# A change to a kernel

A Trainium2 kernel in Tile. Each change is traced through the code before it is run; then its result is given, and at the end why.

## The inputs

From the reference program:

~~~python
D_MODEL = 1024
BATCH = 1
SEQ = 1024
DEPTH = 1
GRID_W = 64
CTX_LEN = 256
A_HEAD_DIM = 64
A_HEADS = D_MODEL // A_HEAD_DIM
A_WIDTH = A_HEADS * A_HEAD_DIM
A_DECAY_LORA = 64
A_ICLR_LORA = 64
A_CONV = 3
R_QK_DIM = 256
R_HEADS = D_MODEL // R_QK_DIM
R_V_DIM = 2 * R_QK_DIM
R_QK_WIDTH = R_HEADS * R_QK_DIM
R_V_WIDTH = R_HEADS * R_V_DIM
R_CHUNK = 128
ROPE_BASE = 10000.0
NORM_EPS = 1e-6
A_GN_EPS = 64e-5
R_GN_EPS = 1e-5
L2_EPS = 1e-12
IN_SIZES = (3 * A_WIDTH, A_WIDTH, 2 * A_DECAY_LORA, 2 * A_ICLR_LORA,
            R_QK_WIDTH, R_QK_WIDTH, R_V_WIDTH, R_V_WIDTH, D_MODEL, D_MODEL)
N_IN = sum(IN_SIZES)
kernel_name = 'hybrid_rwkv7_retention_prefix_block'
_first_inputs = setup_inputs
_narrow_inputs = setup_inputs
~~~

The reference program's inputs, by name, type and shape:

~~~text
x: float32 [1, 1024, 1024]
c: float32 [1, 1024]
ctx: float32 [1, 256, 1024]
c_ctx: float32 [1024]
norm_w: float32 [1, 1024]
ada_w: float32 [1, 1024, 3072]
ada_b: float32 [1, 3072]
w_in: float32 [1, 1024, 12544]
a_conv: float32 [1, 3, 3072]
a_w_up: float32 [1, 2, 64, 1024]
a_w0: float32 [1, 2, 1024]
a_a_up: float32 [1, 2, 64, 1024]
a_a0: float32 [1, 2, 1024]
a_k_k: float32 [1, 1024]
a_k_a: float32 [1, 1024]
a_r_k: float32 [1, 16, 64]
a_ln_w: float32 [1, 1024]
a_ln_b: float32 [1, 1024]
a_w_out: float32 [1, 1024, 1024]
r_decay: float32 [1, 2, 4]
r_ln_w: float32 [1, 2048]
r_ln_b: float32 [1, 2048]
r_w_out: float32 [1, 2048, 1024]
w_out: float32 [1, 1024, 1024]
final_norm_w: float32 [1024]
~~~

## The kernel

This version passes the check below. Parts that the changes do not touch are left out, as marked.

~~~python
import math
from contextlib import ExitStack
import numpy as np
import concourse.bass as bass
from concourse import mybir
F32 = mybir.dt.float32
F32R = mybir.dt.float32r
AF = mybir.ActivationFunctionType
ALU = mybir.AluOpType
PSUM = bass.MemoryType.PSUM
DRAM = bass.MemoryType.DRAM
P = 128
D = 1024
KT = 8
CTX = 256
LAT = 1024
T = CTX + LAT
NPAIR = 8
C = 64
NU = T // C
NCU = CTX // C
# ... lines 22 to 32 left out
XB = 14
# ... lines 34 to 36 left out
WR, WH, AR = 3, 5, 2
RES = 4
MUE = 1
VAE = 0
SSE = 0
BNE = 0
TAIL = 0
# ... lines 44 to 52 stand in the diff
PV_KK, PV_KA, PV_RK, PV_LW, PV_LB, PV_RLW, PV_RLB = 152, 160, 168, 176, 184, 192, 208
NPV = 224
BLOCKS = ((0, 256), (256, 512), (768, 512))
LBLOCKS = BLOCKS[1:]
def constants():
    f = np.float32
    ident = np.eye(P, dtype=f)
# ... lines 60 to 100 left out
        "w_in": tiles(g["w_in"][0]),
# ... lines 102 to 111 left out
class Kern:
    def __init__(self, nc, tc, ins, out):
        self.nc, self.tc, self.ins, self.out = nc, tc, ins, out
# ... lines 115 to 117 left out
    def nm(self, s):
        self.n += 1
        return f"{s}_{self.n}"
    def run(self, upto=9):
        nc, tc, ins = self.nc, self.tc, self.ins
        with ExitStack() as ctx:
# ... lines 124 to 144 left out
            self.vtD = dr("vtD", [NPAIR, 2, 2, C, NU, C])
            self.scD = dr("scD", [NPAIR, P, 2, C])
            self.gD = dr("gD", [NPAIR, P, LAT])
            self.bonD = dr("bonD", [NPAIR, P, LAT])
            self.oD = dr("oD", [NPAIR, P, LAT])
            self.qD = dr("qD", [RH, P, 2, LAT])
            self.kD = dr("kD", [RH, P, 2, T])
            self.vD = dr("vD", [RH, T, 512])
            self.grD = dr("grD", [16, P, LAT])
            self.gateD = dr("gateD", [1, D])
            self.maD = dr("maD", [8, P, LAT])
            self.mbD = dr("mbD", [8, P, LAT])
# ... lines 157 to 164 stand in the diff
                    if upto >= 1:
                        self.phase1a(wp, gps)
                if upto >= 2:
                    self.phase1b()
            if upto >= 4:
# ... lines 170 to 175 stand in the diff
        (eng or nc.vector).tensor_tensor(lo, src, hi.bitcast(F32), op=ALU.subtract)
    def head_sums(self, acc, x, hl, eng=None):
        hi, lo = hl
        self.split(hi, lo, x, eng)
        self.nc.tensor.matmul(acc, self.ones, hi, start=True, stop=False)
        self.nc.tensor.matmul(acc, self.ones, lo, start=False, stop=True)
    def phase0(self, gps):
        nc, tc, ins, pv = self.nc, self.tc, self.ins, self.pv
        with tc.tile_pool(name="p0", bufs=1) as p0, tc.tile_pool(name="p0x", bufs=3) as px, \
                tc.tile_pool(name="p0ps", bufs=2, space=PSUM) as pt, \
                tc.tile_pool(name="p0pa", bufs=1, space=PSUM) as pa:
            xnt = p0.tile([P, KT, T], F32, name="xnt")
# ... lines 188 to 216 left out
            def load_ada(g, half):
                aws.append([px.tile([P, D], F32, tag="x", name=f"aw{g}{half}{i}", bufs=XB) for i in range(2)])
                src = ins["ada_ss"][g, half].rearrange("p (i a) s c -> i p (a s c)", i=2)
                for i, w in enumerate(aws[-1]):
                    nc.sync.dma_start(w, src[i])
            def turn(t):
                if SC[t] == "a":
                    nc.scalar.mul(xs[t], xs[t], ss[:, t:t + 1])
                else:
                    nc.vector.tensor_scalar(xs[t], xs[t], ss[:, t:t + 1], None, op0=ALU.mult)
                for hh in range(2):
                    tp = (pt if hh else gps).tile([P, 4, P], F32, tag="tp" if hh else "gm", name=f"tp{t}{hh}")
                    for k in range(4):
                        self.pin(nc.tensor.transpose(tp[:, k, :], xs[t][:, (4 * hh + k) * P:(4 * hh + k + 1) * P], self.ident))
                    (nc.scalar.copy if hh != FL else nc.vector.tensor_copy)(xnt[:, 4 * hh:4 * hh + 4, t * P:(t + 1) * P], tp)
            def ada(g, half):
                aw = aws.pop(0)
                for q in range(4):
                    self.mm(pr[32 * q:32 * q + 2, :], sil[:, 4 * half + q, :], aw[q // 2][:, 512 * (q % 2):512 * (q % 2) + 512],
                            start=(half == 0), stop=(half == 1))
                if not half:
                    return
                adr = px.tile([P, 512], F32, tag="adr", name=f"adr{g}", bufs=1)
                nc.scalar.copy(adr, pr)
                mp = pa.tile([P, 2, 2, 2], F32, name=f"mod_ps{g}", tag="mod_ps")
                for j in range(4):
                    nc.tensor.matmul(mp[:, j // 2, j % 2, :], adr[:, P * j:P * j + P], self.mask[:, 3 * C + 2:3 * C + 4],
                                     start=True, stop=True)
                m = mod[:, :, 2 * g:2 * g + 2, :]
                for i in range(2):
# ... lines 247 to 259 stand in the diff
            for i, n in enumerate(TURNS):
                for _ in range(n):
                    turn(t)
                    t += 1
                if i < 6:
                    load_ada(1 + i // 2, i % 2)
                ada(i // 2, i % 2)
# ... lines 267 to 269 left out
    def load_w(self, ct, pool):
        nc = self.nc
        raw = pool.tile([P, KT, P], F32, tag="wraw", name=f"wr{ct}", bufs=1)
        nc.sync.dma_start(raw, self.ins["w_in"][ct])
        hi = pool.tile([P, KT, P], F32R, tag="whi", name=f"wh{ct}", bufs=2)
        lo = pool.tile([P, KT, P], F32R, tag="wlo", name=f"wl{ct}", bufs=2)
        self.split(hi, lo, raw)
        return hi, lo
    def gemm(self, ct, blocks, pool, ps, evac):
        nc = self.nc
        hi, lo = self.load_w(ct, pool)
# ... lines 281 to 289 stand in the diff
        with ExitStack() as c:
            l1 = c.enter_context(tc.tile_pool(name="lora", bufs=1, reuse_waits="tile"))
            self.sa = c.enter_context(tc.tile_pool(name="sta", bufs=1, reuse_waits="tile"))
            self.aps = c.enter_context(tc.tile_pool(name="aps", bufs=3, space=PSUM, reuse_waits="tile"))
            self.tps = c.enter_context(tc.tile_pool(name="tps", bufs=1, space=PSUM, reuse_waits="tile"))
            self.scanm = l1.tile([P, NU // 2 * (C + 1)], F32, name="scanm")
            nc.gpsimd.memset(self.scanm, 1.0)
# ... lines 297 to 303 left out
            for w, fn in ((0, AF.Tanh), (1, AF.Copy)):
                full = self.slot("lf")
                self.gemm(32 + w, BLOCKS, wp, gps, lambda t0, n, a: nc.scalar.activation(full[:, t0:t0 + n], a, fn))
                hi, lo = self.slot("lh", F32R)[:, :T], self.slot("ll", F32R)[:, :T]
                self.split(hi, lo, full[:, :T])
                for d in range(2):
                    rows = slice(64 * d, 64 * d + 64)
                    nc.gpsimd.tensor_copy(self.lx[w][d][0:64], hi[rows])
                    nc.gpsimd.tensor_copy(self.lx[w][d][64:128], lo[rows])
            fill = []
            sp = self.sa
            for h in range(RH):
                for part in range(2):
                    fill.append(lambda h=h, part=part: self.rope_proj(
                        34 + 2 * h + part, self.qD[h][:, part, :], part, 160, False, wp, gps, sp))
                    fill.append(lambda h=h, part=part: self.rope_proj(
                        42 + 2 * h + part, self.kD[h][:, part, :], part, 0, True, wp, gps, sp))
            late = [(82 + i, self.maD[i]) for i in range(8)], [(90 + i, self.mbD[i]) for i in range(8)]
            for ct, dst in [x for y in zip(*late) for x in y][16 - self.early:]:
                fill.append(lambda ct=ct, dst=dst: self.gate_proj(ct, dst, False, wp, gps, sp))
            fill.reverse()
            total, calls = len(fill), [0]
            def spread():
                calls[0] += 1
                while fill and total - len(fill) < (total - RES) * calls[0] // (6 * NPAIR):
                    fill.pop()()
            self.filler_tile = spread
            bonus = lambda: None
# ... lines 332 to 339 stand in the diff
    def conv_proj(self, ct, wi, lat_only, wp, gps, name):
        nc, pv = self.nc, self.pv
        xp = self.slot("xp")
        nc.gpsimd.memset(xp[:, 257:259], 0.0)
        nc.gpsimd.memset(xp[:, 1283:1284], 0.0)
        if not lat_only:
            nc.gpsimd.memset(xp[:, 0:1], 0.0)
        off = lambda t0: 1 + t0 + (2 if t0 >= CTX else 0)
        self.gemm(ct, LBLOCKS if lat_only else BLOCKS, wp, gps,
                  lambda t0, n, a: nc.scalar.copy(xp[:, off(t0):off(t0) + n], a))
# ... lines 350 to 357 left out
    def stage_a(self, p, wp, gps, bonus):
        nc, pv = self.nc, self.pv
        col = lambda base: pv[:, base + p:base + p + 1]
        ur = self.sa.tile([P, 2, 2, P], F32, tag="st", name=self.nm("ur"), bufs=3)
        nc.sync.dma_start(ur, self.ins["lup"][p])
        uh = self.l1.tile([P, 2, 2, P], F32R, tag="uph", name=self.nm("uph"), bufs=1)
        ul = self.upl
        nc.scalar.copy(uh, ur)
        nc.vector.tensor_tensor(ul[0:64], ur[0:64], uh[0:64].bitcast(F32), op=ALU.subtract)
        self.up = uh, ul
# ... lines 368 to 374 left out
        hi, lo, rn = self.slot("sh", F32R), self.slot("sl", F32R), self.slot("rn")
        for (t0, n) in BLOCKS:
# ... lines 377 to 383 left out
        for d in range(2):
            src = vc
            if d == 1:
                src = self.slot("vr")
# ... lines 388 to 410 left out
        def bonus():
            bon, hi, lo = self.slot("bon"), self.slot("bh", F32R), self.slot("bl", F32R)
            for b in range(2):
                a = self.aps.tile([P, 512], F32, tag="a", name=self.nm("bon"))
                c = slice(512 * b, 512 * b + 512)
                self.head_sums(a, kds[:, CTX:][:, c], (hi[:, c], lo[:, c]), BNE and nc.gpsimd)
                nc.vector.scalar_tensor_tensor(bon[:, 512 * b:512 * b + 512], a, 0.5, vc[:, CTX + 512 * b:CTX + 512 * b + 512],
                                               op0=ALU.mult, op1=ALU.mult)
            nc.gpsimd.dma_start(self.bonD[p], bon[:, :LAT])
        return bonus
    def lora(self, z, w, d, t0, n):
        (uh, ul), x = self.up, self.lx[w][d]
        self.nc.tensor.matmul(z, uh[:, w, d, :], x[:, t0:t0 + n], start=True, stop=False)
        self.nc.tensor.matmul(z, ul[:, w, d, :], x[:, t0:t0 + n], start=False, stop=True)
    def stage_a_dir(self, p, d, kc, kk, rc, kds):
# ... lines 426 to 436 left out
        for (t0, n) in BLOCKS:
# ... lines 438 to 443 left out
            if d == 1:
                dst = dst[:, ::-1, ::-1]
# ... lines 446 to 450 left out
        for half in (cs[:, :NU // 2 * (C + 1)], cs[:, NU // 2 * (C + 1):]):
            nc.vector.tensor_tensor_scan(half, self.scanm, half, 0.0, op0=ALU.mult, op1=ALU.add)
        pe = self.slot("pe")
        nc.scalar.activation(pe, cs, AF.Exp, scale=-CDEC)
# ... lines 455 to 467 left out
        for (u0, u1) in segs:
# ... lines 469 to 488 left out
    def mm(self, *a, **k):
        return self.pin(self.nc.tensor.matmul(*a, **k))
# ... lines 491 to 494 left out
    def late(self, ins, lead=None):
        last = self.leads[lead] if lead else self.last_pe
        if last is not None:
            self.tc.add_manual_dep(ins.ins, last, mybir.DependencyInfo(
                mybir.DependencyClass.NoSync, mybir.DependencyReason.DATA), reason="order of the engine")
        return ins
    def load(self, dst, src):
        return self.late(self.nc.sync.dma_start(dst, src), "s")
    def lead(self, name, ins):
        self.leads[name] = ins.ins.name
        return ins
    def phase1b(self):
        nc, tc = self.nc, self.tc
        pool = lambda name, **k: tc.tile_pool(name=name, bufs=1, reuse_waits="tile", **k)
        with ExitStack() as c:
            self.rw = c.enter_context(pool("rw", side="right"))
# ... lines 511 to 517 stand in the diff
            gates = [(1, x) for x in gates[:len(gates) - self.early]]
            self.last_pe = None
# ... lines 520 to 541 stand in the diff
        self.debt += min(us, self.left)
        while self.debt > 0:
            t = next(self.work, None)
            if t is None:
                break
            self.debt -= t
            self.left -= t
    def load_job(self, size, ct, out):
        nc = self.nc
        hi, lo = [self.wp.tile([P, size, KT, P], F32R, tag=t, name=self.nm(t), bufs=2) for t in ("whi", "wlo")]
        out += [hi, lo]
        raws = {}
# ... lines 554 to 568 stand in the diff
        for _ in self.load_job(jobs[0][0], jobs[0][1][0], cur):
            pass
        for n, (size, col) in enumerate(jobs):
            hi, lo = cur
            cur = []
            more = self.load_job(jobs[n + 1][0], jobs[n + 1][1][0], cur) if n + 1 < len(jobs) else iter(())
            if size == 2:
                steps, every = self.v_proj(col[1], hi, lo), 27
            else:
                steps, every = self.gate_late(col[1], col[2], hi[:, 0], lo[:, 0], self.nc.gpsimd if n + LASTJ >= len(jobs) else None), 11
            for i, us in enumerate(steps):
                if i % every == 0:
                    next(more, None)
                yield us
            for _ in more:
                pass
    def gate_late(self, dst, silu, hi, lo, eng):
        nc = self.nc
# ... lines 587 to 597 stand in the diff
        nc = self.nc
        st = sp.tile([P, 512], F32, tag="st", name=self.nm("gp"), bufs=2 + (sp is self.sa))
        late = self.late if sp is not self.sa else lambda ins, lead: ins
        late(nc.scalar.activation(st, acc, AF.Tanh, scale=0.5), "a")
        if silu:
            late(nc.vector.scalar_tensor_tensor(st, st, 1.0, acc, op0=ALU.add, op1=ALU.mult), "v")
        (eng or nc.sync).dma_start(dst, st)
    def gate_proj(self, ct, dst, silu, wp, gps, sp):
        self.gemm(ct, LBLOCKS, wp, gps,
                  lambda t0, n, a: self.gate_out(a, dst[:, t0 - CTX:t0 - CTX + n], silu, sp))
    def v_proj(self, dst, hi, lo):
        nc = self.nc
# ... lines 610 to 624 stand in the diff
            nc.sync.dma_start(dst[t * P:(t + 2) * P, :].rearrange("(i q) c -> q i c", q=P), st)
    def rope_proj(self, ct, dst, part, ro, with_ctx, wp, gps, sp):
        nc = self.nc
        if part == 0:
            tab = lambda o, b: self.rope[:, ro + o + 8 * b:ro + o + 8 * b + 8].rearrange(
                "p (r o) -> p r o", o=1).broadcast_to([P, 8, 64])
# ... lines 631 to 635 left out
        def evac(t0, n, a):
            st = sp.tile([P, 512], F32, tag="st", name=self.nm("rp"), bufs=3)[:, :n]
# ... lines 638 to 652 left out
    def ada_gate(self, ps):
        nc, ins = self.nc, self.ins
# ... lines 655 to 659 left out
        yield
        for q in range(2):
            cols = slice(512 * q, 512 * q + 512)
            row = tile("ma", 2)
            self.load(row[0:1], ins["ada_row"][:, cols])
            acc = ps.tile([P, 512], F32, tag="ps", name=self.nm("gacc"), bufs=2)
            for k in range(KT):
                aw = tile("raw", WR)
                self.load(aw, ins["ada_g"][k, :, cols])
                nc.tensor.matmul(acc[0:1], sil[:, k:k + 1], aw, start=(k == 0), stop=(k == KT - 1))
            nc.vector.tensor_tensor(row[0:1], acc[0:1], row[0:1], op=ALU.add)
            nc.vector.tensor_scalar(row[0:1], row[0:1], 0.5, None, op0=ALU.mult)
# ... lines 672 to 691 stand in the diff
    def drain(self):
        for _ in self.inv:
            pass
    def load_k(self, dst, p, d, u0, rows=slice(0, P)):
        if u0 < NCU:
            self.nc.sync.dma_start(dst, self.kcD[p, d, rows].rearrange("p (u j) -> p u j", j=C))
# ... lines 698 to 726 stand in the diff
                for r in (0, 32):
                    rs = slice(b + r, b + r + 32)
                    self.late(nc.scalar.mul(dt[rs, 4 * q:4 * q + 8, :], pa[rs, :, r:r + 32], 0.5), "a")
# ... lines 730 to 742 stand in the diff
            t3 = tmp[:, :n * m].rearrange("p (a b) -> p a b", b=m)
# ... lines 744 to 767 stand in the diff
                    self.mm(pi[b + 32:b + 64, l, :], t[b:b + 32, l, 32:64], tnq[b:b + 32, l, :], start=True, stop=True)
            for b in (0, 64):
                self.late(nc.scalar.mul(t[b + 32:b + 64, :, 0:32], pi[b + 32:b + 64], -1.0), "a")
            yield
            pi = self.pA.tile([P, 16, 32], F32, tag="A", name=self.nm("I"))
            for l in range(16):
# ... lines 774 to 783 stand in the diff
        ka = rw.tile([P, 3, 4, C], F32, tag="ka", name=self.nm("ka"), bufs=4)
        if d is not None:
            nc.sync.dma_start(bk, self.bkD[p, d][:, u0:u0 + 4, :])
            for h, ch, va in self.HEADS:
                self.load_k(ka[ch, 2 * h], p, d, u0, ch)
            scale = self.pc[:, p, d, u0:u0 + 4].rearrange("q (u o) -> q u o", o=1)
            return bk, ka, scale, True
        two = lambda t: t.rearrange("q (d u) c -> q d u c", d=2)
        nc.sync.dma_start(two(bk), self.bkD[p].rearrange("d q u c -> q d u c")[:, :, u0:u0 + 2, :])
        o = C * (u0 - NCU)
        kr = lambda rows, a: self.krD[p, :, rows, a, o:o + 2 * C].rearrange("d q j -> q d j")
        pair = lambda t: t.rearrange("q (d u) c -> q d (u c)", d=2)
        for h, ch, va in self.HEADS:
            nc.sync.dma_start(pair(ka[ch, 2 * h]), kr(ch, 0))
        nc.sync.dma_start(pair(ka[:, 1]), kr(slice(0, P), 1))
        scale = self.pc[:, p, :, u0:u0 + 2].rearrange("q d (u o) -> q d u o", o=1)
        return bk, ka, scale, False
    def chunk_mats(self, loads):
        nc, rw = self.nc, self.rw
        bk, ka, scale, ctx = loads
        aa = None
        strict = lambda va: self.mask[va, 2 * C:3 * C].rearrange("p (o c) -> p o c", o=1).broadcast_to([64, 4, C])
        if ctx:
            pk = self.pA.tile([P, 4, C], F32, tag="A", name=self.nm("A"))
            for i in range(4):
                for h, ch, va in self.HEADS:
                    self.mm(pk[va, i, :], bk[ch, i, C - C * h:2 * C - C * h], ka[ch, 2 * h, i, :], start=True, stop=True)
            for h, ch, va in self.HEADS:
                nc.vector.tensor_tensor(ka[va, 2 * h], pk[va], strict(va), op=ALU.mult)
            nc.gpsimd.tensor_tensor(bk, bk, scale.broadcast_to([P, 4, 2 * C]), op=ALU.mult)
        else:
            aa = self.wp.tile([P, 2, 4, C], F32, tag="aa", name=self.nm("aa"), bufs=4)
            pas = [self.pA.tile([P, 4, 2, C], F32, tag="A", name=self.nm("A")) for _ in range(2)]
            for i in range(4):
                for h, ch, va in self.HEADS:
                    self.mm(pas[h][:, i], bk[ch, i, :], ka[ch, h:h + 2, i, :], start=True, stop=True)
            for h, ch, va in self.HEADS:
                pa = pas[h]
                m = self.mask[:, C * h:C * h + C].rearrange("p (o c) -> p o c", o=1).broadcast_to([P, 4, C])
                nc.vector.tensor_tensor(ka[va, 2 * h], pa[va, :, h], strict(va), op=ALU.mult)
                nc.vector.tensor_tensor(aa[:, h], pa[:, :, 1 - h], m, op=ALU.mult)
            b4 = bk.rearrange("q (d u) c -> q d u c", d=2)
            nc.gpsimd.tensor_tensor(b4, b4, scale.broadcast_to([P, 2, 2, 2 * C]), op=ALU.mult)
        bt = rw.tile([P, 4, 2 * C], F32, tag="bt", name=self.nm("bt"), bufs=4)
        return ka, aa, bt, bk
# ... lines 829 to 831 left out
        pt = self.pA.tile([P, 4, 2 * C], F32, tag="A", name=self.nm("bt"))
# ... lines 833 to 836 left out
    def chain_step(self, chains, sv, uv, pcs, extra, new=None, out=None):
        nc, rw = self.nc, self.rw
        px = self.pC.tile([P, 4, C], F32, tag="C", name=self.nm("X"))
        for ci, (ka, rho, aa, bt, t2) in enumerate(chains):
# ... lines 841 to 845 left out
        if new is not None:
            sp = rw.tile([P, 4, C], F32, tag="sp", name=self.nm("sp"), bufs=1)
            for h, ch, va in self.HEADS:
                nc.gpsimd.tensor_tensor(sp[ch], sv[ch, h], pcs[ch].broadcast_to([64, 4, C]), op=ALU.mult)
        extra[0]()
        self.gap()
        pu = self.pC.tile([P, 4, C], F32, tag="C", name=self.nm("U"))
        for ci, (ka, rho, aa, bt, t2) in enumerate(chains):
            for h, ch, va in self.HEADS:
                self.mm(pu[ch, ci, :], t2[ch], xs[ch, ci, :], start=True, stop=True)
            if out is not None:
                po, first, last = out
                for h, ch, va in self.HEADS:
# ... lines 859 to 865 stand in the diff
            ps = self.pC.tile([P, 4, C], F32, tag="C", name=self.nm("S"))
            for ci, (ka, rho, aa, bt, t2) in enumerate(chains):
                for h, ch, va in self.HEADS:
                    self.mm(ps[ch, ci, :], bt[:, C * h:C * h + C], uv[:, h, ci, :], start=True, stop=True)
            with self.tc.high_priority(offset=URGENT):
                for h, ch, va in self.HEADS:
                    self.lead("v", nc.vector.tensor_tensor(new[h], ps[ch], sp[ch], op=ALU.add))
        if out is not None:
            for ci, (ka, rho, aa, bt, t2) in enumerate(chains):
                for h, ch, va in self.HEADS:
                    self.mm(po(va, ci), uv[:, h, ci, :], aa[:, h, :], start=False, stop=(last and ci == 3), skip_group_check=True)
        extra[2]()
        self.gap()
    def step_inv(self):
        next(self.inv, None)
    def chain_ctx(self, pd, t2):
        nc, rw = self.nc, self.rw
        new = lambda tag: rw.tile([P, 2, 4, C], F32, tag=tag, name=self.nm(tag), bufs=2)
        p0 = pd[0][0]
        def values(s):
            vals[s] = new("sv"), new("uv")
            for t in vals[s]:
                for h, ch, va in self.HEADS:
                    src = self.vtD[p0:p0 + 2, :, h, :, s, :].rearrange("p d q c -> q p d c")
                    nc.sync.dma_start(t[va, h].rearrange("q (p d) c -> q p d c", d=2), src)
        vals = {}
        mats, ld = [], None
        for x in pd + [None]:
# ... lines 894 to 901 left out
            ld = nx
        self.fill(2.0)
        self.chunk_turn(mats[-1])
        for h, ch, va in self.HEADS:
            nc.gpsimd.memset(vals[0][0][ch, h], 0.0)
        for s in range(4):
            sv, uv = vals[s]
            chains = [(ka[:, :, s], None, None, bt[:, s], t2[:, 4 * ci + s, :]) for ci, (ka, aa, bt, bk) in enumerate(mats)]
            pcs = self.pc[:, p0:p0 + 2, :, s:s + 1].rearrange("q p d o -> q (p d) o")
            if s < 3:
                values(s + 1)
                dst = [vals[s + 1][0][ch, h] for h, ch, va in self.HEADS]
            else:
                end = rw.tile([P, 4, C], F32, tag="xs", name=self.nm("send"), bufs=1)
                dst = [end[ch] for h, ch, va in self.HEADS]
# ... lines 917 to 955 stand in the diff
            nxt = []
# ... lines 957 to 974 stand in the diff
                if i == 1:
                    def last():
# ... lines 977 to 986 stand in the diff
                for a in range(2):
                    for h, ch, va in self.HEADS:
                        (nc.sync if more else nc.gpsimd).dma_start(self.oD[2 * pp + a, ch], oT[va, a])
    def put(self, po, oT, g):
        nc = self.nc
        f = oT[:, :, P * g:P * g + P]
        r = oT[:, :, LAT - P * g - P:LAT - P * g][:, :, ::-1]
        for d, o in enumerate((f, r)):
            src = po.rearrange("p (a d) u c -> p a d (u c)", d=2)[:, :, d]
            if g < 4:
                nc.scalar.copy(o, src)
            else:
                nc.vector.tensor_tensor(o, src, o, op=ALU.add)
    def phase2(self):
        nc, tc = self.nc, self.tc
        with ExitStack() as c:
            pool = lambda name, **k: tc.tile_pool(name=name, bufs=1, reuse_waits="tile", **k)
# ... lines 1004 to 1017 left out
    def weights(self, src):
        raw, hi, lo = [self.wp.tile(list(src.shape), dt, tag=tag, name=self.nm(tag), bufs=bufs) for tag, dt, bufs in
# ... lines 1020 to 1023 left out
    def act(self, src, k, t0, tag, pool=None):
# ... lines 1025 to 1029 left out
    def prod(self, acc, w, a, first, last):
        hi, lo = w
# ... lines 1032 to 1036 left out
    def out_a(self, ps):
        nc = self.nc
        for t0 in (0, 512):
# ... lines 1040 to 1042 left out
            for m in range(8):
                pa = ps.tile([P, 512], F32, tag="ps", name=self.nm("ya"), bufs=2)
# ... lines 1045 to 1056 left out
        parts = lambda: [self.wp.tile([P, 512], F32R, tag=t, name=self.nm(t), bufs=b) for t, b in (("hi", WH), ("lo", WH))]
# ... lines 1058 to 1064 left out
        nc.scalar.activation(sq, pq, AF.Ln, bias=self.eps[:, 1:2], scale=1.0 / 64)
        nc.scalar.activation(sq, sq, AF.Exp, scale=-0.5)
        nc.vector.tensor_tensor(x, x, sq, op=ALU.mult)
        nc.vector.tensor_scalar(x, x, col(PV_LW), col(PV_LB), op0=ALU.mult, op1=ALU.add)
        for src, op in ((self.bonD, ALU.add), (self.gD, ALU.mult)):
# ... lines 1070 to 1076 left out
        nc, ins = self.nc, self.ins
# ... lines 1078 to 1088 left out
        nc.scalar.activation(flat(self.cd), flat(self.lg), AF.Exp, scale=float(P))
# ... lines 1090 to 1092 left out
        nc, re, ins = self.nc, self.re, self.ins
        one = lambda name, shape: re.tile(shape, F32, name=name)
        for tag, shape, bufs, dt in (("s1", [P, 2, 512], S1, F32), ("s0", [P, 2, 512], S0, F32), ("on", [P, 512], ON, F32),
                                     ("qd", [P, 2, P], 2, F32), ("rs", [P, 2, 256], RS, F32), ("vr", [P, 512], VR, F32)):
            self.rt(tag, shape, bufs, dt)
        dist, io = one("dist", [P, 4, P]), one("io", [P, 2, P])
        self.tails, self.loads = [], 0
# ... lines 1100 to 1107 left out
    def rt(self, tag, shape, bufs, dt=F32):
# ... lines 1109 to 1151 left out
        mm = self.nc.tensor.matmul
# ... lines 1153 to 1171 left out
        kt = self.ret_load(self.kD[h], 0)
# ... lines 1173 to 1219 left out
        on = self.rt("on", [P, 512], ON)
        st = self.rt("bst", [P, 6], 4)
# ... lines 1222 to 1242 left out
        nc, ins = self.nc, self.ins
# ... lines 1244 to 1249 left out
        for t0 in (0, 512):
# ... lines 1251 to 1275 left out
                def part(t, g):
                    if g not in w:
                        w[g] = self.weights(ins["wo"][:, g:g + 2, cols])
                    hi, lo = w[g]
                    for k in range(2):
                        ah, al = [mg[g + k][:, i, P * t:P * t + P] for i in range(2)]
                        nc.tensor.matmul(accs[t], ah, hi[:, k], start=(g + k == 0), stop=False)
                        nc.tensor.matmul(accs[t], ah, lo[:, k], start=False, stop=False)
                        nc.tensor.matmul(accs[t], al, hi[:, k], start=False, stop=(g + k == 7))
# ... lines 1285 to 1307 left out
def kernel(**inputs):
# ... lines 1309 to 1313 left out
    ins = {k[3:]: nc.dram_tensor(k, v.shape, F32, kind="ExternalInput").ap() for k, v in arrays.items()}
# ... lines 1315 to 1319 left out
~~~

## The check

Each version is built for the chip and then run in the instruction-level simulator with its race detector on. The run must end, and the outputs must be finite and agree with the reference within bounds. A version can fail by a data race, a semaphore race, a deadlock, NaN or inf, wrong values, a read of memory that it has not written, or a refusal by the build. The simulator fills memory that was never written with NaN and refuses most reads of bytes that still belong to an earlier tile. Tile gives a tile its slot at its first write; tiles of one tag take their slots in the order in which the code first writes them, while other ready work may be reordered; a deadlock over slots is found when the kernel is built. The race detector takes semaphore waits and drains, with what follows from them, as order. Queue order serves between TensorE's matmuls and transposes, except in the row-tile case below; on another engine it does not order a compute instruction's write after an earlier compute instruction's read, whatever the distance. It also counts as data races, when nothing orders them, two engines on one PSUM bank and 32-partition quadrant, reads included; two matmuls from different row tiles of one tiling mode into one bank and quadrant; and two Pool instructions in which different Q7 cores both read or both write the same 16 partitions, the cores being counted from each operand's start partition. A wait on an engine's compute instruction covers its earlier compute instructions. Most reads of SBUF or PSUM bytes last written under another tensor's name are refused, padding included.

## Change 1, to the kernel above

~~~diff
--- before.py
+++ after.py
@@ -44,9 +44,11 @@
 SLOTS = 11
 MF = 2.0
 HEAD = 2.6
+HOLD = 8.0
 FIRSTL = 14
 LASTJ = 2
 VEC = 2.2
+TV = 0.62
 HEAD_FILL = 28.0
 URGENT = 3000
 PV_C, PV_CC, PV_NW, PV_AB, PV_CV, PV_W0, PV_A0 = 0, 8, 16, 24, 48, 120, 136
@@ -157,8 +159,11 @@
             self.orD = dr("orD", [16, P, LAT])
             with ExitStack() as c1:
                 up = c1.enter_context(tc.tile_pool(name="u", bufs=1))
-                self.uh = [up.tile([P, T], F32R, name=f"uh{k}") for k in range(KT)]
-                self.ul = [up.tile([P, T], F32R, name=f"ul{k}") for k in range(KT)]
+                self.ctx_pool = c1.enter_context(ExitStack())
+                uc = self.ctx_pool.enter_context(tc.tile_pool(name="uc", bufs=1))
+                part = lambda pool, name, n: [pool.tile([P, n], F32R, name=f"{name}{k}") for k in range(KT)]
+                self.uh, self.ul = [part(up, n, LAT) for n in ("uh", "ul")]
+                self.uhc, self.ulc = [part(uc, n, CTX) for n in ("uhc", "ulc")]
                 with tc.tile_pool(name="w1a", bufs=2) as wp, \
                         tc.tile_pool(name="gps1", bufs=4, space=PSUM, reuse_waits="tile") as gps:
                     self.phase0(gps)
@@ -170,6 +175,10 @@
                 self.phase2()
             if hasattr(self, "dump"):
                 self.dump()
+    def hi(self, k, t0, n):
+        return self.uh[k][:, t0 - CTX:t0 - CTX + n] if t0 >= CTX else self.uhc[k][:, t0:t0 + n]
+    def lo(self, k, t0, n):
+        return self.ul[k][:, t0 - CTX:t0 - CTX + n] if t0 >= CTX else self.ulc[k][:, t0:t0 + n]
     def split(self, hi, lo, src, eng=None):
         nc = self.nc
         nc.scalar.copy(hi, src)
@@ -247,13 +256,13 @@
                     nc.vector.tensor_tensor(m[:, i], mp[:, i], pvc(PV_AB + 8 * i + 2 * g), op=ALU.add)
                 nc.vector.scalar_tensor_tensor(m[:, 1], m[:, 1], 1.0, pvc(PV_NW + 2 * g), op0=ALU.add, op1=ALU.mult)
             def affine(k):
-                x, hi = xnt[:, k], self.uh[k]
+                x = xnt[:, k]
                 eng = nc.gpsimd if k % 2 else nc.vector
                 for cc, a, b in ((1, 0, CTX), (0, CTX, T)):
                     scale, shift = mod[:, 1, k, cc:cc + 1], mod[:, 0, k, cc:cc + 1]
-                    nc.scalar.activation(hi[:, a:b], x[:, a:b], AF.Identity, scale=scale, bias=shift)
+                    nc.scalar.activation(self.hi(k, a, b - a), x[:, a:b], AF.Identity, scale=scale, bias=shift)
                     eng.tensor_scalar(x[:, a:b], x[:, a:b], scale, shift, op0=ALU.mult, op1=ALU.add)
-                nc.vector.tensor_tensor(self.ul[k], x, hi.bitcast(F32), op=ALU.subtract)
+                    nc.vector.tensor_tensor(self.lo(k, a, b - a), x[:, a:b], self.hi(k, a, b - a).bitcast(F32), op=ALU.subtract)
             load_ada(0, 0)
             load_ada(0, 1)
             t = 0
@@ -281,9 +290,9 @@
         for (t0, n) in blocks:
             acc = ps.tile([P, 512], F32, tag="gm", name=self.nm("gm"))
             for k in range(KT):
-                nc.tensor.matmul(acc[:, :n], hi[:, k, :], self.uh[k][:, t0:t0 + n], start=(k == 0), stop=False)
-                nc.tensor.matmul(acc[:, :n], hi[:, k, :], self.ul[k][:, t0:t0 + n], start=False, stop=False)
-                nc.tensor.matmul(acc[:, :n], lo[:, k, :], self.uh[k][:, t0:t0 + n], start=False, stop=(k == KT - 1))
+                nc.tensor.matmul(acc[:, :n], hi[:, k, :], self.hi(k, t0, n), start=(k == 0), stop=False)
+                nc.tensor.matmul(acc[:, :n], hi[:, k, :], self.lo(k, t0, n), start=False, stop=False)
+                nc.tensor.matmul(acc[:, :n], lo[:, k, :], self.hi(k, t0, n), start=False, stop=(k == KT - 1))
             evac(t0, n, acc[:, :n])
     def phase1a(self, wp, gps):
         nc, tc, ins, pv = self.nc, self.tc, self.ins, self.pv
@@ -332,8 +341,9 @@
             for p in range(NPAIR):
                 bonus = self.stage_a(p, wp, gps, bonus)
             while fill:
+                if len(fill) == 2:
+                    bonus()
                 fill.pop()()
-            bonus()
     def slot(self, name, dt=F32):
         t = self.sa.tile([P, NU * (C + 1)], dt, tag="s", name=self.nm(name), bufs=SLOTS)
         return t
@@ -511,7 +521,8 @@
             self.pA, self.pC, self.pO, self.gps = [
                 c.enter_context(tc.tile_pool(name=n, bufs=b, space=PSUM, reuse_waits="tile"))
                 for n, b in (("pA", 4), ("pC", 1), ("pO", 1), ("gps2", 2))]
-            self.st = c.enter_context(tc.tile_pool(name="st1b", bufs=2, reuse_waits="tile"))
+            st = ExitStack()
+            self.st = st.enter_context(tc.tile_pool(name="st1b", bufs=2, reuse_waits="tile"))
             values = [(2, (50 + 4 * h + 2 * v, self.vD[h][:, 256 * v:256 * v + 256])) for h in range(RH) for v in range(2)]
             gates = [(66 + i, self.grD[i], True) for i in range(16)]
             gates += [x for i in range(8) for x in ((82 + i, self.maD[i], False), (90 + i, self.mbD[i], False))]
@@ -520,22 +531,26 @@
             self.leads = dict.fromkeys("va")
             self.t2 = {}
             with pool("wv") as self.wp:
-                self.begin(values, 48)
+                self.begin(values, 48, HOLD)
                 self.rwkv_ctx()
+                first = self.lat_first()
                 self.end()
+            st.close()
+            self.ctx_pool.close()
+            self.st = c.enter_context(tc.tile_pool(name="st1c", bufs=2, reuse_waits="tile"))
             with pool("wg") as self.wp:
-                self.begin(gates, 3 * 16 * NPAIR // 2)
-                self.rwkv_lat()
+                self.begin(gates, 3 * 16 * NPAIR // 2, 0.0)
+                self.rwkv_lat(*first)
                 self.end()
-    def begin(self, jobs, gaps):
+    def begin(self, jobs, gaps, hold):
         self.left = sum(10 * KT * 3 * 0.107 if size == 2 else 2 * KT * 3 * 0.2135 for size, _ in jobs)
-        self.debt, self.gaps = 0.0, gaps
+        self.debt, self.gaps, self.hold = 0.0, gaps, hold
         self.work = self.filler(jobs)
     def end(self):
         for _ in self.work:
             pass
     def gap(self):
-        share = self.left / max(self.gaps, 1)
+        share = max(self.left - self.hold, 0.0) / max(self.gaps, 1)
         self.gaps -= 1
         self.fill(share)
     def fill(self, us):
@@ -554,15 +569,16 @@
         def fetch(j):
             if j < 2 * size:
                 raws[j] = self.rw.tile([P, 4, P], F32, tag="hn", name=self.nm("wraw"), bufs=3)
-                nc.sync.dma_start(raws[j], self.ins["w_in"][ct + j // 2][:, 4 * (j % 2):4 * (j % 2) + 4, :])
+                k = 4 * (j // size)
+                nc.sync.dma_start(raws[j], self.ins["w_in"][ct + j % size][:, k:k + 4, :])
         fetch(0)
         for j in range(2 * size):
             fetch(j + 1)
             for q in range(0, 4, 2):
-                k = 4 * (j % 2) + q
-                h, r = hi[:, j // 2, k:k + 2], raws[j][:, q:q + 2]
+                k = 4 * (j // size) + q
+                h, r = hi[:, j % size, k:k + 2], raws[j][:, q:q + 2]
                 self.late(nc.scalar.copy(h, r), "a")
-                self.late(nc.vector.tensor_tensor(lo[:, j // 2, k:k + 2], r, h.bitcast(F32), op=ALU.subtract), "v")
+                self.late(nc.vector.tensor_tensor(lo[:, j % size, k:k + 2], r, h.bitcast(F32), op=ALU.subtract), "v")
                 yield
     def filler(self, jobs):
         cur = []
@@ -587,11 +603,11 @@
         for (t0, n) in LBLOCKS:
             acc = self.gps.tile([P, 512], F32, tag="gm", name=self.nm("gm"))
             for k in range(KT):
-                self.mm(acc, hi[:, k, :], self.uh[k][:, t0:t0 + n], start=(k == 0), stop=False)
+                self.mm(acc, hi[:, k, :], self.hi(k, t0, n), start=(k == 0), stop=False)
                 yield 0.2135
-                self.mm(acc, hi[:, k, :], self.ul[k][:, t0:t0 + n], start=False, stop=False)
+                self.mm(acc, hi[:, k, :], self.lo(k, t0, n), start=False, stop=False)
                 yield 0.2135
-                self.mm(acc, lo[:, k, :], self.uh[k][:, t0:t0 + n], start=False, stop=(k == KT - 1))
+                self.mm(acc, lo[:, k, :], self.hi(k, t0, n), start=False, stop=(k == KT - 1))
                 yield 0.2135
             self.gate_out(acc, dst[:, t0 - CTX:t0 - CTX + n], silu, self.st, eng)
     def gate_out(self, acc, dst, silu, sp, eng=None):
@@ -610,15 +626,15 @@
         for t in range(0, 10, 2):
             acc = self.gps.tile([P, 2, 256], F32, tag="gm", name=self.nm("gv"))
             for i in range(2):
-                ts = slice((t + i) * P, (t + i + 1) * P)
+                ts = (t + i) * P, P
                 o = acc[:, i, :].rearrange("p (a b) -> p a b", a=2)
                 for k in range(KT):
                     wh, wl = hi[:, :, k, :], lo[:, :, k, :]
-                    self.mm(o, self.uh[k][:, ts], wh, start=(k == 0), stop=False)
+                    self.mm(o, self.hi(k, *ts), wh, start=(k == 0), stop=False)
                     yield 0.107
-                    self.mm(o, self.uh[k][:, ts], wl, start=False, stop=False)
+                    self.mm(o, self.hi(k, *ts), wl, start=False, stop=False)
                     yield 0.107
-                    self.mm(o, self.ul[k][:, ts], wh, start=False, stop=(k == KT - 1))
+                    self.mm(o, self.lo(k, *ts), wh, start=False, stop=(k == KT - 1))
                     yield 0.107
             st = self.st.tile([P, 2, 256], F32, tag="st", name=self.nm("vst"), bufs=2)
             self.late(nc.scalar.copy(st, acc), "a")
@@ -672,20 +688,29 @@
             nc.sync.dma_start(self.gateD[:, cols], row[0:1])
         yield
     HEADS = ((0, slice(0, 64), slice(64, 128)), (1, slice(64, 128), slice(0, 64)))
-    def invert(self, n):
+    def subs(self, n):
         if n < 2:
-            subs = [(p, d, 0) for p in range(4 * n, 4 * n + 4) for d in range(2)]
-        else:
-            pp, half = divmod(n - 2, 2)
-            subs = [(p, d, NCU + 8 * half + 4 * q) for q in range(2) for p in (2 * pp, 2 * pp + 1) for d in range(2)]
-        self.inv = self.inverses(n, subs) if n < 2 + NPAIR else iter(())
+            return [(p, d, 0) for p in range(4 * n, 4 * n + 4) for d in range(2)]
+        pp, half = divmod(n - 2, 2)
+        return [(p, d, NCU + 8 * half + 4 * q) for q in range(2) for p in (2 * pp, 2 * pp + 1) for d in range(2)]
+    def inverse(self, n):
+        job = {}
+        yield from self.inv_keys(n, job)
+        us = 0.0
+        for t in self.inv_vec(job):
+            us += t
+            if us > VEC:
+                us = 0.0
+                yield
+        yield
+        yield
+        yield from self.inv_join(job)
     def rwkv_ctx(self):
         pds = [[(p, d) for p in range(4 * g, 4 * g + 4) for d in range(2)] for g in range(2)]
-        self.invert(0)
-        while next(self.inv, 0) is None:
+        for _ in self.inverse(0):
             self.fill(HEAD)
         for g in range(2):
-            self.invert(g + 1)
+            self.inv = self.inverse(g + 1)
             for q in range(2):
                 self.chain_ctx(pds[g][4 * q:4 * q + 4], self.t2[g][q])
             self.drain()
@@ -698,29 +723,38 @@
         else:
             src = self.krD[p, d, rows, 0].rearrange("p (u j) -> p u j", j=C)
             self.nc.sync.dma_start(dst, src[:, u0 - NCU:u0 - NCU + 4, :])
-    def inverses(self, n, subs):
+    def inv_tile(self, name):
+        return self.rw.tile([P, 32, 32], F32, tag="inv", name=self.nm(name), bufs=3)
+    def inv_keys(self, n, job, extra=None):
         nc, rw = self.nc, self.rw
-        inv = lambda name: rw.tile([P, 32, 32], F32, tag="inv", name=self.nm(name), bufs=3)
+        subs = self.subs(n)
         def load(q):
             r = []
-            for sub in subs[q:q + 2]:
-                p, d, u0 = sub
+            for g, (p, d, u0) in enumerate(subs[q:q + 2]):
                 kt, bi = [rw.tile([P, 4, C], F32, tag=t, name=self.nm(t), bufs=2) for t in ("kt", "bi")]
-                self.load_k(kt, *sub)
+                if not g:
+                    self.load_k(kt, p, d, u0)
                 for h, ch, va in self.HEADS:
-                    nc.sync.dma_start(bi[ch], self.bkD[p, d, ch, u0:u0 + 4, C * h:C * h + C])
+                    if g:
+                        self.load_k(kt[va], p, d, u0, ch)
+                    nc.sync.dma_start(bi[va if g else ch], self.bkD[p, d, ch, u0:u0 + 4, C * h:C * h + C])
                 r.append((bi, kt))
             return r
         nxt = load(0)
-        dt = inv("D")
-        self.t2[n] = t2 = [rw.tile([P, 16, C], F32, tag="t2", name=self.nm("T2"), bufs=4) for _ in range(2)]
+        pool = extra or rw
+        job["D"] = dt = extra.tile([P, 32, 32], F32, tag="D", name=self.nm("D"), bufs=1) if extra else self.inv_tile("D")
+        more = extra and n % 3 == 1
+        self.t2[n] = t2 = [(extra if more else rw).tile([P, 16, C], F32, tag="t2", name=self.nm("T2"), bufs=2 if more else 4)
+                           for _ in range(2)]
+        job["t2"] = t2
         yield
         for q in range(0, 8, 2):
             pa = self.pA.tile([P, 8, C], F32, tag="A", name=self.nm("B"))
-            for i in range(8):
-                bi, kt = nxt[i // 4]
-                for h, ch, va in self.HEADS:
-                    self.mm(pa[ch, i, :], bi[ch, i % 4, :], kt[ch, i % 4, :], start=True, stop=True)
+            for i in range(4):
+                for g, (bi, kt) in enumerate(nxt):
+                    for h, ch, va in self.HEADS:
+                        rows = va if g else ch
+                        self.mm(pa[ch, 4 * g + i, :], bi[rows, i, :], kt[rows, i, :], start=True, stop=True)
             if q < 6:
                 nxt = load(q + 2)
             for b in (0, 64):
@@ -730,13 +764,15 @@
                 ln = slice(4 * (q % 4), 4 * (q % 4) + 8)
                 self.late(nc.scalar.mul(t2[q // 4][b:b + 32, ln, 32:64], pa[b:b + 32, :, 32:64], 0.5), "a")
             yield
-        et = inv("E")
+    def inv_vec(self, job):
+        nc, rw = self.nc, self.rw
+        dt, t2 = job["D"], job["t2"]
+        et = self.inv_tile("E")
+        tl = self.inv_tile("TL")
+        nc.sync.dma_start(tl, self.ins["k_eye32"].rearrange("p (a b) -> p a b", b=32))
         for i in range(0, 32, 8):
             self.late(nc.vector.transpose(et[:, i:i + 8], dt.rearrange("p u t -> p t u")[:, i:i + 8]), "v")
-        yield
-        tl = inv("TL")
-        nc.sync.dma_start(tl, self.ins["k_eye32"].rearrange("p (a b) -> p a b", b=32))
-        us = 0.0
+            yield TV
         for j in range(31):
             n, m = 31 - j, j + 1
             tmp = rw.tile([P, 256], F32, tag="tmp", name=self.nm("tmp"), bufs=1)
@@ -744,24 +780,27 @@
             self.late(nc.vector.tensor_tensor(t3, et[:, j + 1:, j:j + 1].broadcast_to([P, n, m]),
                                     tl[:, j:j + 1, 0:m].broadcast_to([P, n, m]), op=ALU.mult), "v")
             self.late(nc.vector.tensor_tensor(tl[:, j + 1:, 0:m], tl[:, j + 1:, 0:m], t3, op=ALU.subtract), "v")
-            us += 0.35 + n * m / 480
-            if us > VEC:
-                us = 0.0
-                yield
-        td = inv("TD")
+            yield self.sub_us(j)
+        td = self.inv_tile("TD")
         for i in range(0, 32, 8):
             self.late(nc.vector.transpose(td.rearrange("p u i -> p i u")[:, i:i + 8], tl[:, i:i + 8]), "v")
-        yield
-        tn = inv("TN")
+            yield TV
+        job["TN"] = tn = self.inv_tile("TN")
         for i in range(0, 32, 8):
             self.late(nc.vector.transpose(tn.rearrange("p u j -> p j u")[:, i:i + 8], tl.rearrange("p i j -> p j i")[:, i:i + 8]), "v")
-        yield
-        yield
+            q, b = divmod(i // 8, 2)
+            b *= 64
+            t, tdq = t2[q], td[:, 16 * q:16 * q + 16]
+            self.late(nc.scalar.copy(t[b + 32:b + 64, :, 32:64], tdq[b + 32:b + 64]), "a")
+            self.late(nc.scalar.copy(t[b:b + 32, :, 0:32], tdq[b:b + 32]), "a")
+            yield TV
+    @staticmethod
+    def sub_us(j):
+        return 0.35 + (31 - j) * (j + 1) / 480
+    def inv_join(self, job):
+        nc = self.nc
         for q in range(2):
-            ln = slice(16 * q, 16 * q + 16)
-            t, tdq, tnq = t2[q], td[:, ln], tn[:, ln]
-            for b in (0, 64):
-                self.late(nc.scalar.copy(t[b + 32:b + 64, :, 32:64], tdq[b + 32:b + 64]), "a")
+            t, tnq = job["t2"][q], job["TN"][:, 16 * q:16 * q + 16]
             pi = self.pA.tile([P, 16, 32], F32, tag="A", name=self.nm("I"))
             for l in range(16):
                 for b in (0, 64):
@@ -774,10 +813,37 @@
                 for b in (0, 64):
                     self.mm(pi[b:b + 32, l, :], t[b + 32:b + 64, l, 0:32], t[b + 32:b + 64, l, 32:64], start=True, stop=True)
             for b in (0, 64):
-                self.late(nc.vector.tensor_copy(t[b:b + 32, :, 0:32], tdq[b:b + 32]), "v")
                 self.late(nc.scalar.copy(t[b:b + 32, :, 32:64], pi[b:b + 32]), "a")
                 nc.gpsimd.memset(t[b + 32:b + 64, :, 0:32], 0.0)
             yield
+    def inv_gap(self, t):
+        per, g = divmod(t, 24)
+        last = 1 + NPAIR
+        n = 4 + per
+        if g == 4 and n <= last:
+            self.jobs[n] = {}
+            self.keys = self.inv_keys(n, self.jobs[n], self.wp)
+        if g in (4, 7, 10, 13, 16) and n <= last:
+            next(self.keys)
+        if g in (19, 22, 1, 4):
+            n = 3 + per - (g < 19)
+            if 3 <= n <= last:
+                if g == 19:
+                    self.join = self.inv_join(self.jobs[n])
+                next(self.join)
+        if t == 0 or g == 17:
+            n = 3 + per + (g == 17)
+            self.vec = self.inv_vec(self.jobs[n]) if n <= last else iter(())
+            self.vec_us, self.vec_gaps, self.owed = 12 * TV + sum(map(self.sub_us, range(31))), 24 if t else 17, 0.0
+        self.owed += self.vec_us / self.vec_gaps
+        while self.owed > 0.0:
+            us = next(self.vec, None)
+            if us is None:
+                break
+            self.owed -= us
+        if g == 16:
+            for _ in self.vec:
+                pass
     def chunk_loads(self, p, u0, d=None):
         nc, rw = self.nc, self.rw
         bk = rw.tile([P, 4, 2 * C], F32, tag="bk", name=self.nm("bk"), bufs=4)
@@ -859,7 +925,7 @@
                     self.mm(po(va, ci), sv[ch, h, ci, :], rho[ch], start=(first and ci == 0), stop=False, skip_group_check=True)
         with self.tc.high_priority(offset=URGENT):
             for h, ch, va in self.HEADS:
-                self.lead("a" if h else "v", (nc.scalar.copy if h else nc.vector.tensor_copy)(uv[ch, h], pu[ch]))
+                self.lead("a", nc.scalar.copy(uv[ch, h], pu[ch]))
         extra[1]()
         self.gap()
         if new is not None:
@@ -917,39 +983,43 @@
             self.chain_step(chains, sv, uv, pcs, 3 * (self.step_inv,), dst)
         nc.sync.dma_start(self.scD[p0:p0 + 2].rearrange("a p d c -> p a d c"),
                             end.rearrange("p (a d) c -> p a d c", a=2))
-    def rwkv_lat(self):
+    def lat_loads(self, pp, g):
+        return [self.chunk_loads(2 * pp + a, NCU + 2 * g) for a in range(2)]
+    def lat_values(self, pp, g):
+        nc, rw = self.nc, self.rw
+        p0 = 2 * pp
+        r = [rw.tile([P, 2, 4, 2, C], F32, tag=tag, name=self.nm(tag), bufs=2) for tag in ("sv", "uv")]
+        u0 = NCU + 2 * g
+        for t in r:
+            for h, ch, va in self.HEADS:
+                src = self.vtD[p0:p0 + 2, :, h, :, u0:u0 + 2, :].rearrange("p d q u c -> q (p d) (u c)")
+                nc.sync.dma_start(t[va, h].rearrange("q n u c -> q n (u c)"), src)
+        if g == 0:
+            for h, ch, va in self.HEADS:
+                for a in range(2):
+                    nc.sync.dma_start(r[0][ch, h, 2 * a:2 * a + 2, 0, :], self.scD[p0 + a, ch])
+        return r
+    def lat_first(self):
+        return self.lat_loads(0, 0), self.lat_values(0, 0)
+    def rwkv_lat(self, ld, vals):
         nc, rw = self.nc, self.rw
         groups = [(pp, g) for pp in range(NPAIR // 2) for g in range(8)]
-        def values(pp, g):
-            p0 = 2 * pp
-            r = [rw.tile([P, 2, 4, 2, C], F32, tag=tag, name=self.nm(tag), bufs=2) for tag in ("sv", "uv")]
-            u0 = NCU + 2 * g
-            for t in r:
-                for h, ch, va in self.HEADS:
-                    src = self.vtD[p0:p0 + 2, :, h, :, u0:u0 + 2, :].rearrange("p d q u c -> q (p d) (u c)")
-                    nc.sync.dma_start(t[va, h].rearrange("q n u c -> q n (u c)"), src)
-            if g == 0:
-                for h, ch, va in self.HEADS:
-                    for a in range(2):
-                        nc.sync.dma_start(r[0][ch, h, 2 * a:2 * a + 2, 0, :], self.scD[p0 + a, ch])
-            return r
-        def loads(n):
-            pp, g = groups[n]
-            return [self.chunk_loads(2 * pp + a, NCU + 2 * g) for a in range(2)]
-        ld = loads(0)
-        vals = values(0, 0)
-        self.fill(MF)
-        mats = [self.chunk_mats(x) for x in ld]
-        self.fill(MF)
-        ld = loads(1)
+        self.jobs = {3: {}}
+        keys = self.inv_keys(3, self.jobs[3])
+        next(keys)
+        mats = []
+        for x in ld:
+            mats.append(self.chunk_mats(x))
+            next(keys)
+            self.fill(MF)
+        ld = self.lat_loads(*groups[1])
         for m in mats:
             self.chunk_turn(m)
+            next(keys)
+            self.fill(MF)
         for n, (pp, g) in enumerate(groups):
             if g == 0:
                 oT = self.wp.tile([P, 2, LAT], F32, tag="oT", name=self.nm("oT"), bufs=1)
-            if g % 4 == 0:
-                self.drain()
-                self.invert(3 + 2 * pp + g // 4)
             more = n + 1 < len(groups)
             svt, uvt = vals
             po = self.pO.tile([P, 4, 2, C], F32, tag="O", name=self.nm("O"))
@@ -957,18 +1027,18 @@
             def mat(i):
                 if more:
                     nxt.append(self.chunk_mats(ld[i]))
-                self.step_inv()
+                self.inv_gap(6 * n + 3 * i)
             def turn(i):
-                self.step_inv()
                 if more:
                     self.chunk_turn(nxt[i])
+                self.inv_gap(6 * n + 3 * i + 2)
             for i in range(2):
                 s = 2 * g + i
                 t2 = self.t2[2 + 2 * pp + s // 8][s % 8 // 4]
                 chains = [(ka[:, :, 2 * d + i], ka[:, 1, 2 * d + i], aa[:, :, 2 * d + i], bt[:, 2 * d + i],
                            t2[:, 4 * (2 * a + d) + s % 4, :]) for a, (ka, aa, bt, bk) in enumerate(mats) for d in range(2)]
                 if i == 0 and more:
-                    vals = values(*groups[n + 1])
+                    vals = self.lat_values(*groups[n + 1])
                 nv = svt[:, :, :, 1] if i == 0 else vals[0][:, :, :, 0]
                 dst = [nv[ch, h] for h, ch, va in self.HEADS] if s < 15 else None
                 pcs = self.pc[:, 2 * pp:2 * pp + 2, :, NCU + s:NCU + s + 1].rearrange("q p d o -> q (p d) o")
@@ -977,10 +1047,10 @@
                         nonlocal ld
                         turn(1)
                         if n + 2 < len(groups):
-                            ld = loads(n + 2)
+                            ld = self.lat_loads(*groups[n + 2])
                         self.put(po, oT, g)
                 self.chain_step(chains, svt[:, :, :, i], uvt[:, :, :, i], pcs,
-                                (lambda: mat(i), self.step_inv, last if i else lambda: turn(0)), dst,
+                                (lambda: mat(i), lambda: self.inv_gap(6 * n + 3 * i + 1), last if i else lambda: turn(0)), dst,
                                 (lambda va, ci: po[va, ci, i, :], i == 0, i == 1))
             mats = nxt
             if g == 7:
~~~

### Trace

1. Hunks in order.
- Constants `HOLD`, `TV`: pacing.
- `run`: `uh`/`ul` split into LAT tiles (pool `u`) and CTX tiles (new pool `uc`, held by `ctx_pool`).
- `hi`/`lo` helpers, used by `affine`, `gemm`, `gate_late`, `v_proj`.
- `phase1a`: last `bonus()` runs when `len(fill) == 2`.
- `phase1b`: `st1b` and `uc` close after `wv`; `st1c` opens; `lat_first()` runs before `end()`.
- `begin`/`gap`: `hold`.
- `load_job`: order of `ct` and `k`.
- `invert`/`inverses` become `subs`, `inverse`, `inv_keys`, `inv_vec`, `inv_join`; new operand rows for the `pa` matmuls; tags `inv`, `D`, `t2`, `kt`, `bi`, PSUM tag `A`.
- `inv_gap`: new schedule.
- `chain_step`: both `uv` copies on ScalarE.
- `rwkv_lat`: job 3 keys in the prologue; `drain`/`invert` removed.

2. `hi`/`lo`. Block (0,256) reads `uhc[k][:, 0:256]`; (256,512) reads `uh[k][:, 0:512]`; (768,512) reads `[512:1024]`. In `v_proj` tiles start at 0, 128 (ctx), 256 to 1152 (offsets 0 to 896, end 1024). No range crosses CTX. `affine` writes both parts under the same names. After `ctx_pool.close()` only `gate_late` with `LBLOCKS` reads, so only `uh`/`ul`. `uc` is entered after `up` and closed after `wv` and `st1b`; the PSUM pools and right-side `rw` remain. How the builder treats that close order is not printed.

3. `bonus`. Does `len(fill)` reach 2? `spread` pops at most `(total - RES) * calls // 48`; with 48 calls RES = 4 items remain, so lengths 4, 3, 2, 1 occur and `bonus()` runs once. The call sites of `filler_tile` are left out.

4. `load_job`. size 2: j = 0..3 gives (ct, k=0), (ct+1, 0), (ct, 4), (ct+1, 4); the split writes `hi[:, j % 2, 4*(j//2)+q]` from the same raw. size 1: j = 0, 1 gives k = 0, 4 at index 0, as before. All of `hi` and `lo` is covered with matching data.

5. The new `pa` matmuls in `inv_keys`. `pa` is `[P, 8, C]` fp32: 8·64·4 = 2048 bytes, one bank. HEADS: h=0 has ch 0:64, va 64:128; h=1 the reverse. The loads put head h of sub g=1 on partitions `va`, and the matmul reads `rows = va`, so the values are right. Issue order for i = 0:
- g0,h0: operands 0:64, output `pa[0:64, 0]`
- g0,h1: operands 64:128, output `pa[64:128, 0]`
- g1,h0: operands 64:128, output `pa[0:64, 4]`
- g1,h1: operands 0:64, output `pa[64:128, 4]`

The Trainium skill, "TensorE: Matmul & The Clock Gate", states that the row tile follows the operands' start partition and the column tile the output's. So all four have K=64, M=64, one tiling mode, at tiles (0,0), (64,64), (64,0), (0,64). The first and third come from row tiles 0 and 64 and both write quadrants 0 and 1 of the same bank; the second and fourth do so for quadrants 2 and 3. In the old loop `pa[ch]` was always written from rows `ch`, so each quadrant had one row tile.

Does anything order them? `mm` only calls `pin`, whose body is left out; `late` beside it adds `NoSync` edges. The outputs are disjoint columns (0 and 4), and no instruction of another engine stands between. The Trainium skill, "PSUM — Partial Sum Buffer", states that writes from different row tiles of one tiling mode into one bank and quadrant collide, whatever the columns, and that software must synchronise them. The check lists the same pair as a race and excludes queue order across row tiles. `chunk_mats` shows the contrast: the latent branch gives each head its own tile, `pas[h]`, and the ctx branch writes `pk[va]` always from `ch`. The pair is first issued in `inverse(0)`, at the start of `rwkv_ctx`, q = 0, and is unordered on every schedule: a PSUM race.

6. Tag `inv`, bufs 3, in `inverse` (ctx). D slot 1, E slot 2, TL slot 3 by DMA. TD takes D's slot, free after the four `et` transposes. TN takes E's, free after j = 30. TD's readers are now the ScalarE copies inside `inv_vec`; TN's are the first `pi` matmuls of `inv_join`. The next D comes only after the previous `inverse` has run to its end. No cycle.

7. Copies moved into `inv_vec`. i//8 = 0..3 gives (q,b) = (0,0), (0,64), (1,0), (1,64). Each writes `t[b+32:b+64, :, 32:64]` and `t[b:b+32, :, 0:32]`. `inv_keys` wrote `t[b:b+32, ln, 32:64]`; `inv_join` writes `t[b+32:b+64, :, 0:32]`. The join matmuls read only `t[b:b+32, l, 32:64]`, `t[b+32:b+64, l, 0:32]`, `t[b+32:b+64, l, 32:64]`, all written before. The early block `t[b:b+32, :, 0:32]` is touched by nothing else in `inv_keys` or `inv_join`.

8. `inv_gap` by hand; t = 6n + 3i + {0,1,2}, 0..191, last = 9. The prologue calls `next(keys)` 1+2+2 = 5 times: setup and q = 0, 2, 4, 6. t=0: vec of job 3, drained at g=16. Keys of job 4 at t = 4, 7, 10, 13, 16: five calls. t=17: vec of job 4. Join of job 3 at t = 19, 22, then 25, 28 (per 1, n = 3+1−1 = 3): four calls against two yields per q, the visible body giving four. At t = 1, 4, n = 2 is skipped. Job 8 (keys in per 4) and job 9 (keys in per 5, vec t=137 to 160, join 163 to 172). Use: group n needs `t2[2 + n//4]`; `t2[3]` first at t=24 with s=8, half q=0, joined at t=22; half q=1 at s=12, group 6, t=36, joined at 28. `t2[9]` at group 28, t=168, q=0 joined at 166. All in time.

9. Slots in the latent phase. `rw` tag `t2`, bufs 4, pairs: jobs 2, 3, 5, 6, 8, 9; jobs 4, 7 in `wg`. Job 5 writes from t=31, job 2 is last read at t=23; job 6 from t=55, job 3 ends at 47; job 7 from t=79 reuses job 4's until 71... job 4 is read in t = 48..71, so free; job 8 from t=103, job 5 ends at 95. Tag `inv`: job 3 D, E, TL, then TD3, TN3; E4 takes TL3's slot at t=17; TL4 takes TD3's, already read; TD4 needs TN3's slot, released by the join at t=25, while TD4 comes near t=38. Tag `D`, bufs 1: D5 at t=31, D4 read at t=17 to 19. No deadlock shows. Space: `uc` frees 16·1024 = 16 KiB; `wg` gains D 4 KiB and t2 8 KiB.

10. `chain_step` copies read `pu` from one engine now; `leads["v"]` is still set at the `new[h]` add. `lat_first` allocates only in `rw`, and reads `scD` after `chain_ctx` stores it.

11. Weighing. Steps 2 to 4 and 6 to 10 show no fault; the early pool close is an open build risk without printed evidence. Step 5 gives two row tiles writing one bank and quadrant with only queue order, met at the first inverse on every schedule. The forecast is a data race on `pa`.

Verdict before the run: it fails with a data race (chance of passing: 14 in 100).

### Result

The version failed with a data race.

~~~text
PsumBankConflict: PSUM bank conflict (core 0): PE WRITE(B_727_6686) and the earlier PE WRITE(B_727_6686) both use PSUM bank 0, partitions 0-31, and nothing orders them: the earlier instruction is PE instruction #3898 and engine PE is only synchronized with PE instructions through #3872. PSUM collision: two Tensor Engine matmuls from different row tiles (stationary operands at SBUF partitions 0 and 64, tiling mode 64x64) write the same PSUM bank quadrant (partitions 0-63 and 0-63) without ordering. The PE array runs different row tiles of one tiling mode concurrently; on trn2 this is NRT error 1004 (PSUM_COLLISION) at 4 or more fp32 columns per matmul and silently wrong sums at 1-2 columns.
Prior Instruction I-6687 :  PE Matmult wait:S[DMAHW5_49]>=336 out=[dt.float32@B_727_6686_set:[[512, 64], [1, 64]]] in=[dt.float32@kt_709_6612_set:[[256, 64], [1, 64]], dt.float32@bi_710_6613_set:[[256, 64], [1, 64]]] start_tensor_calc=True stop_tensor_calc=True tile_size=(64, 64) tile_position=(0, 0) 
Current Instruction I-6689 :  PE Matmult wait:S[DMAHW0_49]>=352 out=[dt.float32@B_727_6686_set+256:[[512, 64], [1, 64]]] in=[dt.float32@kt_711_6617_set+16384:[[256, 64], [1, 64]], dt.float32@bi_712_6618_set+16384:[[256, 64], [1, 64]]] start_tensor_calc=True stop_tensor_calc=True tile_size=(64, 64) tile_position=(64, 0) 
~~~

## Trying a fix

Step 5 found it: tile `B_727` is the first `pa` of `inv_keys`; I-6687 is g0,h0 at tile_position (0, 0), I-6689 is g1,h0 at (64, 0), 256 elements on. Each `g` needs its own bank, which keeps the new operand rows and the four-tile issue order.

~~~diff
--- before.py
+++ after.py
@@ -750,18 +750,20 @@
         yield
         for q in range(0, 8, 2):
-            pa = self.pA.tile([P, 8, C], F32, tag="A", name=self.nm("B"))
+            pas = [self.pA.tile([P, 4, C], F32, tag="A", name=self.nm("B")) for _ in range(2)]
             for i in range(4):
                 for g, (bi, kt) in enumerate(nxt):
                     for h, ch, va in self.HEADS:
                         rows = va if g else ch
-                        self.mm(pa[ch, 4 * g + i, :], bi[rows, i, :], kt[rows, i, :], start=True, stop=True)
+                        self.mm(pas[g][ch, i, :], bi[rows, i, :], kt[rows, i, :], start=True, stop=True)
             if q < 6:
                 nxt = load(q + 2)
-            for b in (0, 64):
-                for r in (0, 32):
-                    rs = slice(b + r, b + r + 32)
-                    self.late(nc.scalar.mul(dt[rs, 4 * q:4 * q + 8, :], pa[rs, :, r:r + 32], 0.5), "a")
-                ln = slice(4 * (q % 4), 4 * (q % 4) + 8)
-                self.late(nc.scalar.mul(t2[q // 4][b:b + 32, ln, 32:64], pa[b:b + 32, :, 32:64], 0.5), "a")
+            for g, pa in enumerate(pas):
+                u = 4 * (q + g)
+                ln = slice(u % 16, u % 16 + 4)
+                for b in (0, 64):
+                    for r in (0, 32):
+                        rs = slice(b + r, b + r + 32)
+                        self.late(nc.scalar.mul(dt[rs, u:u + 4, :], pa[rs, :, r:r + 32], 0.5), "a")
+                    self.late(nc.scalar.mul(t2[q // 4][b:b + 32, ln, 32:64], pa[b:b + 32, :, 32:64], 0.5), "a")
             yield
     def inv_vec(self, job):
~~~

Bank g=0 takes rows `ch` only and bank g=1 rows `va` only, so each quadrant has one row tile. The lanes written stay 0 to 31 in `D` and 0 to 15 in each `t2`. The key step now holds two of the four `A` slots, both evacuated before its yield, so a slot deadlock looks unlikely. PSUM stays at 8 banks. The main risk is a fault in the latent phase that the early stop hid. Chance of passing: 82 in 100.

The patched version passed the check.

The passing run confirms that separate banks for `g` 0 and 1 remove the race, and that no second fault stops the check; the patched version was not run on a chip. It cures the fault without adding a wait between the matmuls: operand rows and issue order stay. It gives up the shared bank, so each key step holds two `A` slots and issues twelve ScalarE `mul` calls in place of six.

## Why change 1 failed

The rule is in the Trainium skill, "PSUM — Partial Sum Buffer": different row tiles of one tiling mode may not write one bank and quadrant unsynchronised. The earlier kernel was protected by `self.mm(pa[ch, i, :], bi[ch, i % 4, :], kt[ch, i % 4, :], ...)`: one row tile per quadrant. On a chip (not run) these 64-column matmuls would raise error 1004 when they overlap, by that page.

The trace in hindsight. Step 5 decided it. One detail is false: steps 6 and 9 place E before TL on tag `inv`, but `inv_vec` issues the DMA that writes `tl` before the first transpose writes `et`, so TL is first written. Their conclusion, no cycle, does not depend on it.

Step 5 rested on the left-out body of `pin`; the message settles that it gave no order across row tiles. Step 2 left open how the builder treats `self.ctx_pool.close()`; the kernel built, and the patched version closes the pool in the same place and passed, so that doubt is closed, and no slot deadlock arose from steps 6 and 9. Step 3 rested on left-out calls of `filler_tile`; the four join yields of step 8 can be counted in the listing and the diff together. The trace named no second fault, and the patched version met none.

To carry over. When a change moves a matmul's operands to another start partition, or its output into a PSUM tile that other matmuls write, list the row tile and the output partitions of each matmul that writes the same PSUM tile. Two row tiles of one tiling mode writing one bank and quadrant need separate tiles, or a real wait or an explicit drain between them, even at disjoint columns.
